# Planner of the last FFN: when slots are accounted for, how ties are broken, and the load times of the modulation tiles

A Trainium2 kernel in Tile, reviewed for correctness before it was run.

## The reference

~~~python
import jax, jax.numpy as jnp
from jax import lax
import numpy as np
D_MODEL = 2048
BATCH = 1
SEQ = 256
DEPTH = 1
CHUNK = 64
D_MIX = D_MODEL
D_MLSTM = D_MIX // 2
MLSTM_HEADS = 4
MLSTM_HEAD_DIM = D_MLSTM // MLSTM_HEADS
D_RGLRU = D_MIX - D_MLSTM
RG_BLOCKS = 8
RG_BLOCK_DIM = D_RGLRU // RG_BLOCKS
CONV_WIDTH = 4
RG_C = 8.0
D_FF = 5632
FFN_WEIGHT = 0.5
ALPHA = float((2 * DEPTH) ** 0.25)
BETA = float((8 * DEPTH) ** -0.25)
LN_EPS = 1e-5
N_SUBLAYERS = 3
IN_COLS = 4 * D_MLSTM + 2 * MLSTM_HEADS + 2 * D_RGLRU
kernel_name = "hybrid_mlstm_rglru_macaron_block"
def _layer_norm(x, gain=None, bias=None):
    xf = x.astype(jnp.float32)
    mu = xf.mean(-1, keepdims=True)
    var = jnp.square(xf - mu).mean(-1, keepdims=True)
    y = (xf - mu) * lax.rsqrt(var + LN_EPS)
    if gain is not None:
        y = y * gain.astype(jnp.float32) + bias.astype(jnp.float32)
    return y.astype(x.dtype)
def _swiglu(u, w13, w2):
    g, v = jnp.split(u @ w13, 2, axis=-1)
    return (jax.nn.silu(g) * v) @ w2
def _mlstm(q, k, v, i_pre, f_pre):
    B, S, H, Dh = q.shape
    nc = S // CHUNK
    def to_chunks(t):
        t = t.astype(jnp.float32).reshape((B, nc, CHUNK, H) + t.shape[3:])
        return jnp.moveaxis(jnp.moveaxis(t, 1, 0), 3, 2)
    qc = to_chunks(q)
    kc = to_chunks(k) * (Dh ** -0.5)
    vc = to_chunks(v)
    li = to_chunks(i_pre)
    lf = to_chunks(jax.nn.log_sigmoid(f_pre.astype(jnp.float32)))
    tri = jnp.tril(jnp.ones((CHUNK, CHUNK), dtype=bool))
    def step(carry, xs):
        C, n, m = carry
        qb, kb, vb, lib, lfb = xs
        b = jnp.cumsum(lfb, axis=-1)
        d = b[..., :, None] - b[..., None, :] + lib[..., None, :]
        d = jnp.where(tri, d, -jnp.inf)
        inter = b + m[..., None]
        m_t = jnp.maximum(inter, d.max(-1))
        w_intra = jnp.exp(d - m_t[..., None])
        w_inter = jnp.exp(inter - m_t)
        s = jnp.einsum('bhtd,bhsd->bhts', qb, kb) * w_intra
        num = (w_inter[..., None] * jnp.einsum('bhtd,bhde->bhte', qb, C)
               + jnp.einsum('bhts,bhse->bhte', s, vb))
        den = w_inter * jnp.einsum('bhtd,bhd->bht', qb, n) + s.sum(-1)
        h = num / jnp.maximum(jnp.abs(den), jnp.exp(-m_t))[..., None]
        b_last = b[..., -1]
        w_log = b_last[..., None] - b + lib
        m_new = jnp.maximum(b_last + m, w_log.max(-1))
        decay = jnp.exp(b_last + m - m_new)
        w_s = jnp.exp(w_log - m_new[..., None])
        C = decay[..., None, None] * C + jnp.einsum('bhs,bhsd,bhse->bhde', w_s, kb, vb)
        n = decay[..., None] * n + jnp.einsum('bhs,bhsd->bhd', w_s, kb)
        return (C, n, m_new), h
    init = (jnp.zeros((B, H, Dh, Dh), jnp.float32),
            jnp.zeros((B, H, Dh), jnp.float32),
            jnp.zeros((B, H), jnp.float32))
    _, hs = lax.scan(step, init, (qc, kc, vc, li, lf))
    hs = jnp.transpose(hs, (1, 0, 3, 2, 4)).reshape(B, S, H, Dh)
    return hs.astype(v.dtype)
def _causal_depthwise_conv(x, w, b):
    S = x.shape[1]
    xp = jnp.pad(x, ((0, 0), (CONV_WIDTH - 1, 0), (0, 0)))
    y = b
    for tap in range(CONV_WIDTH):
        y = y + xp[:, tap:tap + S] * w[tap]
    return y
def _rg_lru(x, wa, ba, wx, bx, lam):
    B, S, C = x.shape
    xb = x.reshape(B, S, RG_BLOCKS, RG_BLOCK_DIM)
    r = jax.nn.sigmoid(jnp.einsum('bsnd,nde->bsne', xb, wa).reshape(B, S, C) + ba)
    i = jax.nn.sigmoid(jnp.einsum('bsnd,nde->bsne', xb, wx).reshape(B, S, C) + bx)
    log_a = -RG_C * r.astype(jnp.float32) * jax.nn.softplus(-lam.astype(jnp.float32))
    a = jnp.exp(log_a)
    u = jnp.sqrt(-jnp.expm1(2.0 * log_a)) * (i * x).astype(jnp.float32)
    def combine(left, right):
        a1, b1 = left
        a2, b2 = right
        return a1 * a2, a2 * b1 + b2
    _, h = lax.associative_scan(combine, (a, u), axis=1)
    return h.astype(x.dtype)
def setup_inputs(seed: int = 0) -> dict:
    key = jax.random.key(seed)
    ks = jax.random.split(key, 24)
    nrm = jax.random.normal
    f32 = jnp.float32
    x = nrm(ks[0], (BATCH, SEQ, D_MODEL), f32)
    c = nrm(ks[1], (BATCH, D_MODEL), f32)
    w_ada = nrm(ks[2], (DEPTH, D_MODEL, N_SUBLAYERS * 3 * D_MODEL), f32) * D_MODEL ** -0.5
    b_ada = 0.01 * nrm(ks[3], (DEPTH, N_SUBLAYERS * 3 * D_MODEL), f32)
    ffn1_w13 = nrm(ks[4], (DEPTH, D_MODEL, 2 * D_FF), f32) * D_MODEL ** -0.5
    ffn1_w2 = nrm(ks[5], (DEPTH, D_FF, D_MODEL), f32) * (D_FF ** -0.5 * BETA)
    w_in = nrm(ks[6], (DEPTH, D_MODEL, IN_COLS), f32) * D_MODEL ** -0.5
    f_start = 4 * D_MLSTM + MLSTM_HEADS
    b_in = 0.01 * nrm(ks[7], (DEPTH, IN_COLS), f32)
    b_in = b_in.at[:, f_start:f_start + MLSTM_HEADS].add(
        jnp.linspace(3.0, 6.0, MLSTM_HEADS, dtype=f32))
    mlstm_norm_g = 1.0 + 0.02 * nrm(ks[8], (DEPTH, MLSTM_HEADS, MLSTM_HEAD_DIM), f32)
    rg_conv_w = nrm(ks[9], (DEPTH, CONV_WIDTH, D_RGLRU), f32) * CONV_WIDTH ** -0.5
    rg_conv_b = 0.01 * nrm(ks[10], (DEPTH, D_RGLRU), f32)
    rg_wa = nrm(ks[11], (DEPTH, RG_BLOCKS, RG_BLOCK_DIM, RG_BLOCK_DIM), f32) * RG_BLOCK_DIM ** -0.5
    rg_ba = 0.01 * nrm(ks[12], (DEPTH, D_RGLRU), f32)
    rg_wx = nrm(ks[13], (DEPTH, RG_BLOCKS, RG_BLOCK_DIM, RG_BLOCK_DIM), f32) * RG_BLOCK_DIM ** -0.5
    rg_bx = 0.01 * nrm(ks[14], (DEPTH, D_RGLRU), f32)
    a_pow = jax.random.uniform(ks[15], (DEPTH, D_RGLRU), f32, 0.9, 0.999)
    p = a_pow ** (1.0 / RG_C)
    rg_lambda = jnp.log(p) - jnp.log1p(-p)
    w_out = nrm(ks[16], (DEPTH, D_MIX, D_MODEL), f32) * (D_MIX ** -0.5 * BETA)
    ffn2_w13 = nrm(ks[17], (DEPTH, D_MODEL, 2 * D_FF), f32) * D_MODEL ** -0.5
    ffn2_w2 = nrm(ks[18], (DEPTH, D_FF, D_MODEL), f32) * (D_FF ** -0.5 * BETA)
    ln_g = 1.0 + 0.02 * nrm(ks[19], (DEPTH, N_SUBLAYERS, D_MODEL), f32)
    ln_b = 0.01 * nrm(ks[20], (DEPTH, N_SUBLAYERS, D_MODEL), f32)
    return {"x": x, "c": c, "w_ada": w_ada, "b_ada": b_ada,
            "ffn1_w13": ffn1_w13, "ffn1_w2": ffn1_w2,
            "w_in": w_in, "b_in": b_in, "mlstm_norm_g": mlstm_norm_g,
            "rg_conv_w": rg_conv_w, "rg_conv_b": rg_conv_b,
            "rg_wa": rg_wa, "rg_ba": rg_ba, "rg_wx": rg_wx, "rg_bx": rg_bx,
            "rg_lambda": rg_lambda, "w_out": w_out,
            "ffn2_w13": ffn2_w13, "ffn2_w2": ffn2_w2,
            "ln_g": ln_g, "ln_b": ln_b}
def reference(x, c, w_ada, b_ada, ffn1_w13, ffn1_w2, w_in, b_in, mlstm_norm_g,
              rg_conv_w, rg_conv_b, rg_wa, rg_ba, rg_wx, rg_bx, rg_lambda, w_out,
              ffn2_w13, ffn2_w2, ln_g, ln_b):
    B, S, _ = x.shape
    H, Dh = MLSTM_HEADS, MLSTM_HEAD_DIM
    for l in range(DEPTH):
        mod = (jax.nn.silu(c) @ w_ada[l] + b_ada[l]).reshape(B, N_SUBLAYERS, 3, D_MODEL)
        shift, scale, gate = mod[:, :, 0], mod[:, :, 1], mod[:, :, 2]
        def modulate(h, s):
            return _layer_norm(h) * (1.0 + scale[:, s, None, :]) + shift[:, s, None, :]
        y = _swiglu(modulate(x, 0), ffn1_w13[l], ffn1_w2[l])
        x = _layer_norm(ALPHA * x + FFN_WEIGHT * gate[:, 0, None, :] * y, ln_g[l, 0], ln_b[l, 0])
        u = modulate(x, 1)
        proj = u @ w_in[l] + b_in[l]
        q, k, v, o, i_pre, f_pre, x_rg, g_rg = jnp.split(
            proj, [D_MLSTM, 2 * D_MLSTM, 3 * D_MLSTM, 4 * D_MLSTM,
                   4 * D_MLSTM + H, 4 * D_MLSTM + 2 * H,
                   4 * D_MLSTM + 2 * H + D_RGLRU], axis=-1)
        h_m = _mlstm(q.reshape(B, S, H, Dh), k.reshape(B, S, H, Dh),
                     v.reshape(B, S, H, Dh), i_pre, f_pre)
        h_m = (_layer_norm(h_m) * mlstm_norm_g[l]).reshape(B, S, D_MLSTM) * jax.nn.sigmoid(o)
        x_rg = _causal_depthwise_conv(x_rg, rg_conv_w[l], rg_conv_b[l])
        h_r = _rg_lru(x_rg, rg_wa[l], rg_ba[l], rg_wx[l], rg_bx[l], rg_lambda[l])
        h_r = h_r * jax.nn.gelu(g_rg)
        y = jnp.concatenate([h_m, h_r], axis=-1) @ w_out[l]
        x = _layer_norm(ALPHA * x + gate[:, 1, None, :] * y, ln_g[l, 1], ln_b[l, 1])
        y = _swiglu(modulate(x, 2), ffn2_w13[l], ffn2_w2[l])
        x = _layer_norm(ALPHA * x + FFN_WEIGHT * gate[:, 2, None, :] * y, ln_g[l, 2], ln_b[l, 2])
    return x
_drawn_inputs = setup_inputs
def setup_inputs(seed=0):
    import zlib
    import numpy as np
    out = dict(_drawn_inputs(seed))
    spreads = {}
    factors = {'b_ada': 4.294,
     'mlstm_norm_g': 8.0,
     'rg_conv_b': 8.0,
     'rg_ba': 8.0,
     'rg_bx': 8.0,
     'ln_b': 2.912}
    for name, (base, spread) in spreads.items():
        noise = np.random.default_rng([zlib.crc32(name.encode()), seed]).standard_normal(out[name].shape)
        drawn = base * np.exp(spread * noise) if base else spread * noise
        out[name] = __import__('jax').numpy.asarray(drawn.astype(out[name].dtype))
    for name, factor in factors.items():
        out[name] = (out[name] * factor).astype(out[name].dtype)
    return out
~~~

## The kernel before

This version deadlocked:

~~~text
DeadlockException: Deadlock detected!
Tile lfw2_30P7_9655 (needed by I-9656, InstTensorTensor from kernel.py::293) is waiting for a slot of tag 'slot' of pool 'ph' (bufs=6); all of that tag's slots are held by ada135_9613, ht2_9598, rfw2_34_9459, ws1h_9289, yacc0_9114, yacc1_9106.
If the tiles on a line above must be live at the same time, raise bufs= for their tag or give some of them another tag.
  line 1729, in kernel: with tile.TileContext(nc, schedule_with_timeline_sim=True) as tc:
~~~

Parts that the change does not touch are left out, as marked.

~~~python
from contextlib import ExitStack, contextmanager
from itertools import chain
import numpy as np
import concourse.bass as bass
import concourse.tile as tile
from concourse import mybir
from concourse._compat import with_exitstack
from concourse.masks import make_identity
F32 = mybir.dt.float32
F32R = mybir.dt.float32r
AF = mybir.ActivationFunctionType
ALU = mybir.AluOpType
P = 128
D = 2048
S = 256
KT = D // P
NT = S // P
DFF = 5632
NFF = DFF // P
H = 4
DH = 256
CW = 4
RG_C = 8.0
ALPHA = float(2.0 ** 0.25)
EPS = 1e-5
GRP = 8
STAGES = (3, 4, 4, 5)
RAMP = 24
KEPT = 3
EARLY = ((0, 0), (0, 1), (1, 0), (1, 1))
RAMP_RATE = (1.0, 0.8, 1.0, 0.6)
FFN1_RATE = 0.88
MIX_RATE = 0.5
SLOT = 2176
DOUBLE = (2, 4, 6, 8)
HOLD = ("slot", "row")
BY_DMA = ("P2", "P3")
SUMMED = (1, 2, 3, 4, 5, 6, 7, 8, 9)
TURNED = ()
SOONER = True
ANY = ("raw", "lo", "slot", "row", "hi")
HIGH = ("hi", "raw", "lo", "slot", "row")
LOW = ("lo", "raw", "slot", "row", "hi")
ADA_AT = (0, 11, 20, 51, 90, 122, 132, 151, 185, 219, 255, 267, 299, 347, 385, 389)
S4 = "P1 t X t P5 X P6 P3 X P7 P2 G P4 G X V V"
S2 = "P1 t G t P5 G P6 P3 P7 V P2 P4 V"
S10 = "P1 t G t P5 X P6 P3 P2 P4 G X P7 V V"
D6 = "P1 t X t P5 P6 X P3 P7 X P2 P4 X P1 X P5 P6 X P3 P7 X P2 P4 X"
class Held:
    def __init__(self, tile):
        self.tile = tile
    def __getitem__(self, key):
        if isinstance(self.tile, list):
            p, t, c = key
            return self.tile[t][p, c]
        return self.tile[key]
class Place:
    def __init__(self, tags, make, ap=None):
        self.tags, self.make, self.ap = tags, make, ap
        self.left, self.end, self.also, self.whole, self.tag, self.asked = 0, None, [], None, None, False
    def __call__(self):
        if self.ap is None:
            self.ap = self.make(self.tag) if self.tag else self.make()
        return self.ap
class Step:
    def __init__(self, engine, dur, fn, moves):
        self.engine, self.dur, self.fn, self.moves = engine, dur, fn, moves
        self.before, self.after, self.order = set(), set(), set()
        self.places, self.takes = set(), []
        self.due = self.start = self.end = None
class Plan:
    GAP = {"T": 0.3, "V": 0.15, "A": 0.17, "G": 0.1, "Q": 0.0}
    LOADS = 8
    LAND, EACH, AHEAD = 5.6, 2.9, 16.0
    def __init__(self, room):
        self.room = room
        self.steps = []
        self.last, self.seen, self.seq = {}, {}, {}
        self.taken, self.gone = {t: 0 for t in room}, {t: [] for t in room}
        self.free = {e: 0.0 for e in "TVAGQ"}
        self.now = 0.0
    def place(self, tag, make, ap=None):
        tags = (tag,) if isinstance(tag, str) else tag
        p = Place(tags, (lambda _: make()) if isinstance(tag, str) else make, ap)
        if ap is not None and tags:
            p.tag, p.asked = tags[0], True
            self.taken[p.tag] += 1
        return p
    def part(self, whole, key, make):
        p = Place(None, make)
        p.whole = whole
        return p
    def early(self, tag, *times):
        self.gone[tag] = list(times)
    def op(self, engine, dur, fn, reads=(), writes=(), moves=0.0, seq=None, by=None, at=None):
        s = Step(engine, dur, fn, moves)
        s.by = None if by is None else self.now + by
        s.at = at
        if engine == "T":
            s.due = self.now
            self.now += dur
            seq = "T"
        if seq:
            if seq in self.seq:
                s.order.add(self.seq[seq])
            self.seq[seq] = s
        keys = [[k for x in ks for k in (x, *(x.also if isinstance(x, Place) else ()))] for ks in (reads, writes)]
        for k in keys[0]:
            if k in self.last:
                s.before.add(self.last[k])
        for k in keys[1]:
            s.before.update(self.seen.get(k, ()))
            if k in self.last:
                s.before.add(self.last[k])
        for k in keys[0]:
            self.seen.setdefault(k, []).append(s)
        for k in keys[1]:
            self.last[k], self.seen[k] = s, []
        s.before.discard(s)
        for k in (*keys[0], *keys[1]):
            p = k[0] if isinstance(k, tuple) else k
            if isinstance(p, Place):
                p = p.whole or p
                if p.tags and p not in s.places:
                    s.places.add(p)
                    p.left += 1
                    if not p.asked:
                        p.asked = True
                        s.takes.append(p)
        for b in s.before:
            b.after.add(s)
        self.steps.append(s)
        s.created = self.now
        return s
    def lasts(self, s):
        if s.moves:
            return self.LAND + (s.moves - 1.0) * self.EACH if s.moves > 1 else self.LAND
        return s.dur + self.GAP[s.engine]
    def choice(self, s):
        t, used, out = -99.0, {}, []
        for p in s.takes:
            best = None
            for tag in p.tags:
                n = used.get(tag, 0)
                spare = self.room[tag] - self.taken[tag] - len(self.gone[tag]) - n
                if spare > 0:
                    at = -99.0
                elif len(self.gone[tag]) > -spare:
                    at = sorted(self.gone[tag])[-spare]
                else:
                    continue
                if best is None or at < best[0]:
                    best = at, tag
            if best is None:
                return None
            t = max(t, best[0])
            used[best[1]] = used.get(best[1], 0) + 1
            out.append(best[1])
        return t, out
    def run(self):
        for s in reversed(self.steps):
            if s.engine == "T":
                continue
            due = [t.due - self.lasts(s) for t in s.after]
            if s.by is not None:
                due.append(s.by - s.dur)
            if s.at is not None:
                due.append(s.at + self.AHEAD)
            s.due = min(due) if due else s.created + 8.0
            if s.at is not None:
                s.due = max(s.due, s.at + self.AHEAD)
        self.settle()
        for s in sorted(self.steps, key=lambda s: s.start):
            s.fn()
    def settle(self):
        left = {s: len(s.before) + len(s.order) for s in self.steps}
        then = {}
        for s in self.steps:
            for o in s.order:
                then.setdefault(o, []).append(s)
        ready = [s for s in self.steps if not left[s]]
        owed = sorted((s for s in self.steps if s.takes and s.at is None), key=lambda s: s.due)
        mover, rest = -20.0, len(self.steps)
        while rest:
            cands = {}
            loads = 0
            for s in sorted(ready, key=lambda s: s.due):
                if s.engine == "Q":
                    if loads == self.LOADS:
                        continue
                    loads += 1
                t = max([self.free[s.engine], *(b.start + b.dur if b.engine == s.engine and not b.moves else b.end for b in s.before),
                         *(b.start for b in s.order)])
                got = self.choice(s)
                if got is None:
                    continue
                if s.engine == "Q" and s.takes and len(s.takes[0].tags) > 1:
                    spare = sum(self.room[t] - self.taken[t] for t in s.takes[0].tags)
                    first = 0
                    for o in owed:
                        if o.due >= s.due:
                            break
                        first += o is not s and len(o.takes[0].tags) > 1
                    if spare <= first:
                        continue
                t = max(t, got[0])
                if s.engine == "Q":
                    t = max(t, s.due - self.AHEAD)
                cands.setdefault(s.engine, []).append((t, s))
            if not cands:
                raise ValueError("no step can go")
            limit, e = min(((t + s.dur, e) for e, c in cands.items() for t, s in c), key=lambda v: v[0])
            t, s = min(((t, s) for t, s in cands[e] if t < limit or t + s.dur <= limit), key=lambda v: (v[1].due, v[0]))
            s.start = t
            self.free[e] = t + s.dur
            if s.moves:
                mover = max(mover + s.moves * self.EACH, t + self.LAND + (s.moves - 1.0) * self.EACH)
                s.end = mover
            else:
                s.end = t + s.dur + self.GAP[e]
            if s.takes:
                for p, tag in zip(s.takes, self.choice(s)[1]):
                    p.tag = tag
                    if self.room[tag] - self.taken[tag] - len(self.gone[tag]) <= 0:
                        self.gone[tag].remove(min(self.gone[tag]))
                    self.taken[tag] += 1
                if s in owed:
                    owed.remove(s)
            for p in s.places:
                p.left -= 1
                p.end = max(p.end or 0.0, s.end)
                if not p.left:
                    self.taken[p.tag] -= 1
                    self.gone[p.tag].append(p.end)
            ready.remove(s)
            rest -= 1
            for o in (*s.after, *then.get(s, ())):
                left[o] -= 1
                if not left[o]:
                    ready.append(o)
@with_exitstack
def block_kernel(ctx: ExitStack, tc: tile.TileContext, a: dict, out: bass.AP):
    nc = tc.nc
    cst = ctx.enter_context(tc.tile_pool(name="cst", bufs=1))
    big = ctx.enter_context(tc.tile_pool(name="big", bufs=1))
    wp = ctx.enter_context(tc.tile_pool(name="wp", bufs=1))
    psp = ctx.enter_context(tc.tile_pool(name="psp", bufs=8, space=bass.MemoryType.PSUM))
    sm = ctx.enter_context(tc.tile_pool(name="sm", bufs=4))
    ph = ctx.enter_context(tc.tile_pool(name="ph", bufs=1))
    def slot(name, dtype=F32):
        return ph.tile([P, SLOT], dtype, tag="slot", bufs=6, name=name)
    def spare():
        return [slot(w, F32R)[:, 0:2048] for w in ("sh", "sl")]
    def bank(name):
        return psp.tile([P, 512], F32, tag="ps", name=name)
    wide = [False]
    n_raw = [1]
    def raw_tile(name):
        n_raw[0] += wide[0]
        if wide[0] and n_raw[0] % 3 == 0:
            return slot(name)[:, 0:D]
        return wp.tile([P, 2048], F32, tag="raw", bufs=4, name=name)
    credit = [0.0, 0.0]
    fine = [False]
    def load(src, name, into=None, raw=None):
        tick()
        raw = raw or raw_tile("r" + name)
        queue().dma_start(raw, src)
        return raw, name, into
    def split(tile, act, low):
        raw, name, into = tile
        hi, lo = into() if into else [wp.tile([P, 2048], F32R, tag=w, bufs=3, name=w[0] + name) for w in ("hi", "lo")]
        step = 512 if fine[0] else 2048
        cols = [slice(c, c + step) for c in range(0, 2048, step)]
        for w in cols:
            act.copy(cut(hi, w), like(raw[:, w], hi))
        for w in cols:
            low.tensor_sub(cut(lo, w), like(raw[:, w], lo), cut(hi, w).bitcast(F32))
        return hi, lo
    split_now = split
    def load_w(src, name, into=None):
        return split(load(src, name, into), nc.scalar, nc.vector)
    def cut(t, w):
        return t[:, w] if len(t.shape) == 2 else t[:, w.start // P:w.stop // P, :]
    def like(ap, t):
        return ap if len(t.shape) == 2 else ap.rearrange("p (a b) -> p a b", b=P)
    class Pinned:
        def __init__(self, engine):
            self.engine = engine
            self.last = None
        def __getattr__(self, op):
            def issue(*args, **kw):
                self.last = getattr(self.engine, op)(*args, **kw)
                tc.keep_in_program_order(self.last)
                return self.last
            return issue
    V, A, G, T, Q = (Pinned(e) for e in (nc.vector, nc.scalar, nc.gpsimd, nc.tensor, nc.sync))
    def queue():
        return Q if wide[0] else nc.sync
    @contextmanager
    def behind():
        with ExitStack() as stack:
            for e in (V, A, G):
                stack.enter_context(tc.issue_after(e.last.ins))
            yield
    ident = cst.tile([P, P], F32, name="ident")
    make_identity(nc, ident)
    mhalf = cst.tile([P, 1], F32, name="mhalf")
    nc.gpsimd.memset(mhalf, -0.5)
    def rows_of(ps, col):
        for k in range(4):
            T.matmul(ps[:, k * P:(k + 1) * P], col[:, k:k + 1].to_broadcast([P, P]), ident, start=True, stop=True)
    def idle(ps, n):
        for _ in range(n):
            T.matmul(ps[:, 0:P], ident, ident, start=True, stop=True)
    def row_tile(name):
        return big.tile([P, D], F32, tag="row", bufs=2, name=name)
    scb = row_tile("scb")
    sc = cst.tile([P, KT], F32, name="sc")
    nc.scalar.dma_start(sc, a["c"])
    nc.scalar.activation(sc, sc, AF.Silu)
    c_rows = [bank(f"pc{n}") for n in range(4)]
    idle(c_rows[3], 9)
    for n in range(4):
        rows_of(c_rows[n], sc[:, 4 * n:4 * n + 4])
    def tokens(name):
        return big.tile([P, NT, D], F32, tag="x", name=name)
    x = Held(tokens("x0"))
    u2 = big.tile([P, KT, 2, S], F32R, name="u2")
    uh, ul = u2[:, :, 0, :], u2[:, :, 1, :]
    badac = cst.tile([P, 3, 3, KT], F32, name="badac")
    adac = cst.tile([P, 3, 3, KT], F32, name="adac")
    modc = adac[:, :, 0:2, :]
    gate = Held(row_tile("gate0"))
    dr = ctx.enter_context(tc.tile_pool(name="dr", bufs=1, space=bass.MemoryType.DRAM))
    rowd = dr.tile([KT, P], F32, name="rowd")
    xd = dr.tile([P, NT, D], F32, name="xd")
    todo = list(enumerate(_ada_tiles()))
    def ada_tile(vec=nc.vector, parts=1, raw=None):
        i, (s, j, kt) = todo.pop(0)
        raw = raw_tile(f"ada{i}") if raw is None else raw
        base = badac[:, s, j, kt:kt + 1]
        cs = [slice(n * D // parts, (n + 1) * D // parts) for n in range(parts)]
        for c in cs:
            queue().dma_start(raw[:, c], a["w_ada"][i][:, c])
        for n, c in enumerate(cs):
            to = adac[:, s, j, kt:kt + 1] if n == parts - 1 else sc[:, n:n + 1]
            vec.tensor_tensor_reduce(raw[:, c], raw[:, c], scb[:, c], 1.0, base, ALU.mult, ALU.add, to)
            base = to
    def ada_until(s, j, kt):
        while any(key == (s, j, kt) for _, key in todo):
            ada_tile(V if wide[0] else nc.vector)
    def tick():
# ... lines 354 to 357 left out
    def gate_rows(s, weight):
        ps = bank(f"adag{s}")
        nc.tensor.transpose(ps[0:KT, 0:P], adac[:, s, 2, :], ident)
        row = sm.tile([KT, P], F32, tag="grow", bufs=1, name=f"grow{s}")
# ... lines 362 to 366 left out
    def rstd_of(var, name):
        v = sm.tile([P, 1], F32, tag="ve", name="ve" + name)
        nc.gpsimd.tensor_scalar_add(v, var, EPS)
        r = sm.tile([P, 1], F32, tag="rs", name="rs" + name)
        nc.gpsimd.tensor_tensor(r, v, mhalf, op=ALU.pow)
        return r
    def modulate(s, ns, k0, k, act=nc.scalar, vec=nc.vector, kept=None):
        for kt in range(k0, k0 + k, 2):
# ... lines 375 to 380 left out
            u = sm.tile([P, 2, S], F32, tag="u", bufs=2, name=f"u{s}_{kt}")
# ... lines 382 to 439 left out
    def residual(s, t, n, y, sts, add=None):
        c = slice(n * 512, (n + 1) * 512)
        g = sm.tile([P, 512], F32, tag="gy", bufs=2, name=f"gy{s}{t}{n}")
# ... lines 443 to 449 left out
    def rstd_in_order(var, nm, sign=1.0):
        v = sm.tile([P, 1], F32, tag="ve", name="ve" + nm)
        G.tensor_scalar(v, var, sign, EPS, op0=ALU.mult, op1=ALU.add)
        r = sm.tile([P, 1], F32, tag="rs", name="rs" + nm)
        G.tensor_tensor(r, v, mhalf, op=ALU.pow)
        return r
    def boundary(s, ps, hls, order, mm, sts, following, gated=False):
        cs = [slice(c, c + 512) for c in range(0, D, 512)]
        ready = ()
        if following:
            tiles, nm, ready, in_slots, fill, has_time, turn_at = following
            fw = {k: load(tiles[k], f"{nm}{k}", spare if k in in_slots else None) for k in ready}
        g, b = ln_rows(s)
        if following:
            late = [k for k in range(4) if k not in ready]
            fw.update((k, load(tiles[k], f"{nm}{k}")) for k in late)
            sbt = sm.tile([P, 2], F32, tag="sb", bufs=1, name=f"sb{s}")
            sb, sbs = sbt[:, 0:1], sbt[:, 1:2]
        def products(t):
            for n in order[t]:
                if (t, n) not in ps:
                    ps[t, n] = bank(f"tl{s}{t}{n}")
                end = mm(ps[t, n], t, n)
            return end
        def take(t, n):
            gy = ps[t, n]
            if not gated:
                gy = sm.tile([P, 512], F32, tag="gy", bufs=2, name=f"gy{s}{t}{n}")
# ... lines 478 to 483 left out
        def norm(t, early={}):
            mv = sm.tile([P, 2], F32, tag="mv", name=f"mvp{s}{t}")
            V.bn_aggr(mv, sts[t].rearrange("p a b -> p (a b)"))
            r = rstd_in_order(mv[:, 1:2], f"p{s}{t}")
            sq = sums[t] = sm.tile([P, 2, 4], F32, tag="sq", bufs=2, name=f"sq{s}{t}")
            if early:
                nm_ = sm.tile([P, 2], F32, tag="nb", name=f"nbn{s}{t}")
                A.mul(nm_[:, 0:1], mv[:, 0:1], -1.0)
                diag = sm.tile([P, 512], F32, tag="gy", bufs=2, name=f"dm{s}{t}")[:, 0:P]
# ... lines 493 to 500 left out
            for n in sorted(range(4), key=lambda n: n in early):
                c = cs[n]
                if following:
                    V.scalar_tensor_tensor(x[:, t, c], x[:, t, c], r, b[:, c], op0=ALU.mult, op1=ALU.add,
                                           accum_out=sq[:, 0, n:n + 1])
                    junk = sm.tile([P, 512], F32, tag="gy" if t else "u", bufs=2, name=f"junk{s}{t}{n}")
# ... lines 507 to 512 left out
            if following:
                tot = tots[t] = sm.tile([P, 4], F32, tag="tot", bufs=2, name=f"tot{s}{t}")
# ... lines 515 to 519 left out
                nm_ = sm.tile([P, 2], F32, tag="nb", name=f"nbn{s}{t}")
# ... lines 521 to 535 left out
        def u_of(t, pt, k, u=None, js=range(4)):
            if u is None:
                u = sm.tile([P, 4, P], F32, tag="u", bufs=2, name=f"u{s}{t}_{k}")
# ... lines 539 to 553 left out
        def place(name):
            return [wp.tile([P, 2048], F32R, tag=w, bufs=3, name=w[0] + name) for w in ("hi", "lo")]
# ... lines 556 to 563 left out
        def takes(t, ns):
            for n in ns:
                yield from take(t, n)
        def run(steps, m=100):
            for _ in range(m):
                if next(steps, steps) is steps:
                    return
        mrb, sums, tots = {}, {}, {}
# ... lines 572 to 575 left out
        products(0)
        for k in ready:
            fw[k] = split(fw[k], nc.scalar, V)
        run(takes(0, order[0]))
        end = products(1)
        if not following:
            run(norm(0))
            with tc.issue_after(end.ins):
                for n in early:
                    T.matmul(early[n], ident, x[:, 1, cs[n]], start=True, stop=False)
            run(takes(1, order[1]))
            run(norm(1, early))
            return
# ... lines 589 to 591 left out
        one = norm(0)
        other = chain(takes(1, order[1]), norm(1))
        left = [3 * len(order[1]) + 9]
        def go(m):
            run(other, m)
            left[0] -= m
        hl = {**fw, **{k: place(f"{nm}{k}") for k in late}}
        raw_of = {k: fw[k][0] for k in late}
# ... lines 600 to 624 left out
        us[0] = sm.tile([P, 4, P], F32, tag="u", bufs=2, name=f"u{s}0_0")
# ... lines 626 to 633 left out
        for k in (1, 2, 3):
            us[k] = u_of(0, pt[k], k, un.get(k))
            if k not in late:
# ... lines 637 to 640 left out
                mov_u(ps0, fw[k], k, 0, False, False, both=not has_time)
        go(left[0] - 1)
        if has_time:
            for k in ready:
                u_low(0, us[k], k)
        high(raw_of[late[0]], hl[late[0]], 1, 3)
# ... lines 647 to 652 left out
        n_of(1, n1, 2, False)
        whole = [(ps0, raw_of[k], k, j, False, k == 3 and j == 3) for k in late for j in range(4)]
        whole += [(nps, raws[k], k, j, k == fill[0] and j == 0, False) for k in fill for j in range(4)]
        for i, (ps, raw, k, j, first, last) in enumerate(whole):
            if has_time and i == turn_at:
                for n in ready:
                    mov_low(ps0, fw[n], n, 0)
            for n in {turn_at: (0,), turn_at + 1: (1, 3)}.get(i, ()):
# ... lines 661 to 673 left out
        mov_u(ps1, hl[1], 1, 1, False, False)
        two = len(late) > 1
        if two:
            high(raw_of[late[1]], hl[late[1]], 0, 1)
# ... lines 678 to 709 left out
    def new_stats(s):
        return [sm.tile([P, 4, 6], F32, tag="sts", bufs=2, name=f"sts{s}{t}") for t in range(NT)]
    def ffn(s, w13, w2, start, following):
# ... lines 713 to 736 left out
        def swiglu(b, t, g, v):
            sg = sm.tile([P, 512], F32, tag="u", bufs=2, name=f"sg{s}{b}{t}")
# ... lines 739 to 763 left out
        def ramp(ns):
# ... lines 765 to 768 left out
            for st, k in enumerate(STAGES):
                credit[:] = 0.0, RAMP_RATE[st]
                first, last = st == 0, st == len(STAGES) - 1
                if last:
                    new_h(0)
# ... lines 774 to 787 left out
                def products(b, p, pss, j0, j1, pe=nc.tensor):
                    order = [(t, j) for t in range(NT) for j in range(j0, j1)]
                    for t, j in order if b or p else sorted(order, key=lambda tj: tj[1]):
                        tk = slice(t * P, (t + 1) * P)
                        i = (2 * b + p) * k + j
# ... lines 793 to 800 left out
                if first:
# ... lines 802 to 810 left out
                    us = sm.tile([P, 2, S], F32, tag="u", bufs=2, name="u0_0"), sm.tile([P, 2, S], F32, tag="u", bufs=2, name="u0_2")
# ... lines 812 to 815 left out
                    def cast_u(kt):
                        u = us[kt // 2][:, kt % 2, :]
                        A.copy(uh[:, kt, :], u)
                        V.tensor_sub(ul[:, kt, :], u, uh[:, kt, :].bitcast(F32))
                    def whole(b, p, j):
                        i = 2 * b + p
                        for t in range(NT):
# ... lines 823 to 832 left out
                    for g in EARLY:
                        whole(*g, 0)
                    for kt, spot in ((1, free), (2, None)):
                        ada_tile(V, 2)
# ... lines 837 to 840 left out
                        for g in EARLY:
                            end = whole(*g, kt)
                    credit[:] = -RAMP_RATE[0], RAMP_RATE[0]
                    wide[0] = True
                    tile_of(3)
                for b in range(RAMP // 4):
                    for p in range(2):
                        if b == RAMP // 4 - 1 and p == (k > 2) and not last:
                            k1 = k0 + k
                            tile_of(3 * k - 1)
                            wide[0] = st < len(STAGES) - 2
                            ahead = load(a["w13_r"][n_w + 3 * k], f"ra{n_w + 3 * k}")
                            unsplit = [] if first else None
# ... lines 854 to 907 left out
        def g2(gi):
            grp = groups[gi]
            hth, htl = hts[gi]
            nk = len(grp) // 4
            for n in range(4):
                c = slice(n * 512, (n + 1) * 512)
# ... lines 914 to 940 left out
        g2(0)
        for gi in range(2, len(groups)):
            g1(gi)
            if gi == len(groups) - 2:
                ada_until(s, 2, KT - 1)
                gate_rows(s, 0.5)
                credit[0] -= 2.0
            if gi == len(groups) - 1:
                credit[:] = 0.0, 0.0
                g2_kept(gi - 1)
            else:
                g2(gi - 1)
                if gi == len(groups) - 2:
                    for t in range(NT):
                        for n in range(4):
                            residual(s, t, n, yacc[t][:, n * 512:(n + 1) * 512], None)
        ada_until(s + 1, 1, KT - 1)
        hth, htl = hts[len(groups) - 1]
        credit[:] = 0.0, 0.0
        fine[0] = True
# ... lines 961 to 963 left out
    def last_ffn(s, w13, w2):
# ... lines 965 to 976 left out
        makers = {"raw": lambda n, d: wp.tile([P, 2048], d, tag="raw", bufs=4, name=n),
                  "hi": lambda n, d: wp.tile([P, 2048], d, tag="hi", bufs=3, name=n),
                  "lo": lambda n, d: wp.tile([P, 2048], d, tag="lo", bufs=3, name=n),
                  "row": lambda n, d: big.tile([P, D], d, tag="row", bufs=2, name=n),
# ... lines 981 to 991 left out
        def tmp_place(tag, name):
            return place(tag, lambda: sm.tile([P, 512], F32, tag=tag, bufs=2, name=name))
# ... lines 994 to 1086 left out
        def in_x():
            both = place("x", lambda: big.tile([P, 2, KT, P], F32R, tag="x", name="ws0"))
# ... lines 1089 to 1101 left out
        def x_tiles(kgs, ns):
            if not yacc:
                yacc.extend(slot_place(f"yacc{t}") for t in range(NT))
            for n in ns:
# ... lines 1106 to 1116 left out
                yield
        def fast_group(b, quads, xs, steps, then={}):
            i = 8 * b
            single = quads == 1
# ... lines 1121 to 1123 left out
            u = uh, ul
            def part(key, hl, h, k0, t, first, last, again=False):
                if first and key not in ps or (key == "1" and first):
                    ps[key] = bank_place(f"f{key}{b}")
                p = ps[key]
                act = (lambda: u) if h is u else (lambda: hl_of(h))
                pe(12, lambda: mov_t(p(), hl_of(hl), *act(), k0, t, first, last, T, skip_group_check=again),
                   [*hl, *(tokens_of(k0, t) if h is u else h)], [p])
            def normal(key, hl, h, k0, t):
                seen[key] = n = seen.get(key, 0) + 1
                part(key, hl, h, k0, t, n == 1, n == uses[key])
            def raw(q, k, to=None):
                n = f"fw{s}_{b}{2 * q + k}"
                return load(w13[i + 2 * q + k], n, to and to(n))
            def add(to, *more):
                for m in more:
                    op("V", 0.62, lambda m=m: V.tensor_add(to(), to(), m()), reads=[to, m], writes=[to], by=3.0)
            def keep(key, tag, q, bk="1"):
                p = ps[bk]
                if q == 0:
                    f[key] = to = tmp_place(tag, f"f{key}{s}{b}")
                    op("A", 0.5, lambda: A.copy(to(), p()), reads=[p], writes=[to], by=3.0)
                else:
                    add(f[key], p)
            def end(w, q):
                done[w] = done.get(w, 0) + 1
                if w == "P1":
                    keep("1", "u", q)
                elif w == "P6":
                    keep("2", "gy", q)
                elif w == "P7":
                    keep("3", "u", q)
                    if q:
                        add(f["5"], f["3"])
                elif w == "P5" and q == quads - 1:
                    keep("5", "gy", 0, "5")
                elif w == "P3" and q:
                    add(f["2"], f["5"], ps["3"])
                elif w == "V" and q:
                    add(f["2"], ps["5"])
                    add(f["5"], ps["1"])
                for t, (key, g, v, first, last) in enumerate((("2", "1", "2", "P1", "P3"), ("4", "3", "5", "P7", "P7"))):
                    if ("g", t) not in made and seen.get(key) == uses[key] and done.get(first) == quads:
                        made.add(("g", t))
                        add(f[g], ps[key])
                        op("A", 0.52, lambda to=f[g]: A.activation(to(), to(), AF.Silu), reads=[f[g]], writes=[f[g]], by=5.0)
                    if ("g", t) in made and t not in made and done.get("V" if single else last) == (2 if single else quads):
# ... lines 1171 to 1210 left out
            def products(w, q, hl):
                ku = 8 * q
                if w == "P1":
                    part("1", hl, u, ku, 0, True, True)
                elif w == "P5":
                    normal("5", hl, ws[q], 12, 0)
                elif w == "P6":
                    part("1", hl, ws[q], 0, 0, False, True, True)
                elif w == "P3" and single:
                    part("5", hl, ws[q], 4, 0, False, False, True)
                elif w == "P3":
                    normal("3", hl, ws[q], 4, 0)
                elif w == "P7":
                    part("1", hl, ws[q], 8, 0, False, True, True)
                elif w == "P2":
                    normal("2", hl, u, ku + 4, 0)
                elif w == "P4":
                    normal("4", hl, u, ku + 4, 1)
                elif w == "G":
                    for t in range(NT):
                        normal("24"[t], hl, u, 8 + 4 * q, t)
                elif w == "V":
                    for t in range(NT):
                        part("51"[t], hl, u, 8 + 4 * q, t, False, q == 1, True)
            count = {}
            for w in steps.split():
                if w == "X":
                    next(xs)
                elif w == "t":
                    turn()
                else:
# ... lines 1242 to 1254 left out
        def gate_row():
            ps, row = bank_place(f"adag{s}"), place(None, lambda: sm.tile([KT, P], F32, tag="grow", bufs=1, name=f"grow{s}"))
# ... lines 1257 to 1265 left out
        plain_group(0, passed)
        for at in ADA_AT:
            ada(at)
        scaled_x()
# ... lines 1270 to 1274 left out
        for b in range(2, n_b - 1, 2):
# ... lines 1276 to 1279 left out
            if b in DOUBLE:
                if len(ws) == 1:
                    ws.append(sums(1, in_places))
                fast_group(b, 2, xs, D6)
# ... lines 1284 to 1310 left out
        def gated(k, by):
# ... lines 1312 to 1316 left out
            for h in into:
                h.also = [("u", 2 * (k - 1) + i, t) for i in range(2) for t in range(NT)]
            hls[k] = [h() for h in split(p, "", into, by - plan.now)]
        def first_tiles():
# ... lines 1321 to 1366 left out
    bq = cst.tile([P, 33], F32, name="bq")
    rgp = cst.tile([P, 8, 8], F32, name="rgp")
    spt = cst.tile([P, 5, 8], F32, name="spt")
# ... lines 1370 to 1377 left out
    def mixer(following):
# ... lines 1379 to 1393 left out
        def brow(src, c, name):
            r = sm.tile([P, 512], F32, tag="gy", bufs=2, name=name)
# ... lines 1396 to 1417 left out
        hl = wp.tile([P, 2048], F32R, tag="hi", bufs=3, name="hif").rearrange("p (a b) -> p a b", b=P)
# ... lines 1419 to 1430 left out
        gcol = sm.tile([P, 64], F32, tag="gcol", bufs=1, name="gcol")[:, 0:8]
        emc = sm.tile([P, 8], F32, tag="emc", bufs=1, name="emc")
# ... lines 1433 to 1471 left out
        def recurrence():
            for n in range(0, 8, 2):
# ... lines 1474 to 1478 left out
                sq = sm.tile([P, 2, S], F32, tag="u", bufs=2, name=f"sq{n}")
# ... lines 1480 to 1486 left out
        def rg_out():
            for n in range(0, 8, 2):
                b = slice(n, n + 2)
                t2 = sm.tile([P, 2, S], F32, tag="u", bufs=2, name=f"t2{n}")
# ... lines 1491 to 1539 left out
        def head_out(h, dw):
            for t in range(NT):
# ... lines 1542 to 1546 left out
                rd = sm.tile([P, 1], F32, tag="rd", name="rd" + nm)
# ... lines 1548 to 1551 left out
                st = sm.tile([P, 6], F32, tag="hst", name="hst" + nm)
                nc.vector.bn_stats(st, pn[:, 0:DH])
                mv = sm.tile([P, 2], F32, tag="hmv", name="hmv" + nm)
                nc.vector.bn_aggr(mv, st)
                ve = sm.tile([P, 1], F32, tag="hve", name="hve" + nm)
# ... lines 1557 to 1583 left out
        for h in range(H):
            qt_ = sm.tile([P, 2, S], F32, tag="u", bufs=2, name=f"qt{h}")
# ... lines 1586 to 1607 left out
        fine[0] = True
        order = ((2, 3, 0, 1), (2, 0, 3, 1))
        hls = {k: load_w(a["w_out"][k * 4 + 3], f"wo3{k}", {1: rows(8), 3: spare}.get(k)) for k in order[0]}
        def last(ps, t, n):
            for i, k in enumerate(order[t]):
                ah, al = (uh, ul) if k < 2 else (rh, rl)
                mov_t(ps, hls[k], ah, al, k % 2 * 4, t, i == 0, i == 3)
        boundary(s, {}, hls, ((3,), (3,)), last, sts, following)
    def start():
# ... lines 1617 to 1629 left out
        for t in range(NT):
            st = sm.tile([P, 4, 6], F32, tag="st", name=f"stx{t}")
            for n in range(4):
                V.bn_stats(st[:, n, :], x[:, t, n * 512:(n + 1) * 512])
            mv = sm.tile([P, 2], F32, tag="mv", name=f"mvx{t}")
            V.bn_aggr(mv, st.rearrange("p a b -> p (a b)"))
            r = rstd_of(mv[:, 1:2], f"x{t}")
            nb = sm.tile([P, 1], F32, tag="nb", name=f"nbx{t}")
# ... lines 1638 to 1676 left out
def _layout(x, c, w_ada, b_ada, ffn1_w13, ffn1_w2, w_in, b_in, mlstm_norm_g, rg_conv_w, rg_conv_b, rg_wa, rg_ba,
# ... lines 1678 to 1691 left out
    for k in STAGES:
        t = w[k0:k0 + k].transpose(1, 3, 2, 0, 4).reshape(P, -1, k, 512)
        n = 0 if k0 else len(EARLY)
        t = np.concatenate([t[:, :n].transpose(0, 2, 1, 3).reshape(P, -1, 512), t[:, n:].reshape(P, -1, 512)], 1)
        tiles.append(t.reshape(P, -1, 2048).transpose(1, 0, 2))
# ... lines 1697 to 1701 left out
    for j in range(2):
        wif[:, 32 * j:32 * j + 4] = w[:, 4096 + 4 * j:4100 + 4 * j]
        bif[32 * j:32 * j + 4] = b[4096 + 4 * j:4100 + 4 * j]
    order = [slice(4104, 5128), slice(5128, 6152), slice(1024, 2048), slice(0, 1024)]
    o["w_s"] = np.concatenate([_cols(wif)] + [_cols(np.ascontiguousarray(w[:, r])) for r in order])
    o["b_s"] = _chan(np.concatenate([bif] + [b[r] for r in order]))
    o["w_vo"] = np.concatenate([
        _rows(np.ascontiguousarray(w[:, r])).transpose(1, 0, 2, 3).reshape(8, P, 2048)
# ... lines 1710 to 1720 left out
def kernel(**inputs):
# ... lines 1722 to 1725 left out
    aps = {k[3:]: nc.dram_tensor(k, v.shape, mybir.dt.from_np(v.dtype), kind="ExternalInput").ap()
           for k, v in arrays.items()}
    o = nc.dram_tensor("out_dram", (S, D), F32, kind="ExternalOutput").ap()
# ... lines 1729 to 1733 left out
~~~

## The change

The last feed-forward sublayer is laid out by `Plan`, which simulates five engines and the buffer tags, then emits every step in order of its planned start. The change makes every later user of a place start no earlier than the step that takes its slot in the plan, so planned slot lifetimes match those that Tile sees. Ties between ready steps are now broken by creation order, so the same plan comes out of every build. The sixteen load times in `ADA_AT` are retuned for the new plan.

~~~diff
--- before.py
+++ after.py
@@ -40,9 +40,9 @@
 SOONER = True
 ANY = ("raw", "lo", "slot", "row", "hi")
 HIGH = ("hi", "raw", "lo", "slot", "row")
 LOW = ("lo", "raw", "slot", "row", "hi")
-ADA_AT = (0, 11, 20, 51, 90, 122, 132, 151, 185, 219, 255, 267, 299, 347, 385, 389)
+ADA_AT = (0, 20, 31, 51, 95, 122, 132, 151, 185, 203, 219, 267, 299, 347, 389, 400)
 S4 = "P1 t X t P5 X P6 P3 X P7 P2 G P4 G X V V"
 S2 = "P1 t G t P5 G P6 P3 P7 V P2 P4 V"
 S10 = "P1 t G t P5 X P6 P3 P2 P4 G X P7 V V"
 D6 = "P1 t X t P5 P6 X P3 P7 X P2 P4 X P1 X P5 P6 X P3 P7 X P2 P4 X"
@@ -56,9 +56,9 @@
         return self.tile[key]
 class Place:
     def __init__(self, tags, make, ap=None):
         self.tags, self.make, self.ap = tags, make, ap
-        self.left, self.end, self.also, self.whole, self.tag, self.asked = 0, None, [], None, None, False
+        self.left, self.end, self.also, self.whole, self.tag, self.asked, self.taker = 0, None, [], None, None, False, None
     def __call__(self):
         if self.ap is None:
             self.ap = self.make(self.tag) if self.tag else self.make()
         return self.ap
@@ -125,11 +125,16 @@
                     s.places.add(p)
                     p.left += 1
                     if not p.asked:
                         p.asked = True
+                        p.taker = s
                         s.takes.append(p)
+                    elif p.taker:
+                        s.order.add(p.taker)
+        s.order.discard(s)
         for b in s.before:
             b.after.add(s)
+        s.rank = len(self.steps)
         self.steps.append(s)
         s.created = self.now
         return s
     def lasts(self, s):
@@ -183,9 +188,9 @@
         mover, rest = -20.0, len(self.steps)
         while rest:
             cands = {}
             loads = 0
-            for s in sorted(ready, key=lambda s: s.due):
+            for s in sorted(ready, key=lambda s: (s.due, s.rank)):
                 if s.engine == "Q":
                     if loads == self.LOADS:
                         continue
                     loads += 1
~~~

## The check

The check is the build for the chip, then a run in the instruction-level simulator with its race detector on. The run must end, and the outputs must be finite and agree with the reference within bounds. The ways it can end:

A. it passes
B. a data race: two accesses to the same memory (SBUF, PSUM or DRAM) that nothing orders, a PSUM bank conflict among them
C. a semaphore race: a wait that different increments can meet, or an increment or clear that is not ordered with a wait and can change what the wait sees
D. deadlock or hang: instructions wait on each other for ever, whether the build finds the cycle, the simulator stops, or the run times out
E. NaN or inf turns up in an output or on the way
F. wrong values: finite, but they differ from the reference by more than the check allows
G. a read of memory that was never written or still holds another tile's data, or an access out of bounds
H. the build refuses the kernel: no space, an operand or instruction that the hardware rules do not allow, or a check of the builder such as low-precision accumulation
I. the chip stops the program with an error

## The review, before the run

**Slot accounting (highest risk).** In the old message, six tiles hold `slot` while `lfw2_30P7` needs a seventh.
- The plan charges a slot only in the step whose `s.takes` holds the place, which is the first step created that names it.
- Steps writing different parts of one place share no key, so a later-created part could start before the taker.
- `p()` then makes the tile, and Tile gives it a slot at that earlier write. The plan still counts the slot as free. `ht2`, first written shortly before the stuck tile, fits this if its parts are separate steps.

`elif p.taker: s.order.add(p.taker)` closes that gap. `settle` takes `*(b.start for b in s.order)` into the start time. At equal starts, the stable `sorted(self.steps, key=lambda s: s.start)` keeps the earlier-created taker first. So the taker is always emitted first.

**Is the plan then sufficient?**
- A place goes into `gone` only when `p.left` is zero, with `p.end` the largest end of its users. A new taker starts no earlier than the `gone` time it uses, so each slot is a chain of disjoint intervals.
- Every user of an old tile starts before that tile's end, so it is emitted before the next taker.
- With `Pinned` engines in program order, a release depends only on earlier instructions. By induction no slot wait closes a cycle among the planned steps.
- Settling out of time order does no harm. A later-settled step sees only the remaining `gone` times and waits for those.

**Graph bookkeeping.**
- A taker may sit in both `before` and `order` of a step. `left` counts both, and `(*s.after, *then.get(s, ()))` decrements twice. Balanced.
- The new edges run from earlier to later creation, so they add no dependency cycle. `s.order.discard(s)` guards self edges.
- A part resolves through `p = p.whole or p`, so it gets its whole's taker.
- Places made with `ap` have `asked` true and `taker` None, and get no edge. Places with no tags are skipped by `if p.tags`.

**Determinism.** `s.after` is a set, so the order of `ready` could vary between processes. Sorting by `(s.due, s.rank)` is total. `gone` is used only through `sorted` and `min`, so the set order of `s.places` does not matter. `owed` is sorted from the list `steps`.

**Planner starvation.** The extra edges could in principle lead to `raise ValueError("no step can go")`. Due times ignore `order`, so a taker may have a late due. That affects priority and time. The `spare <= first` guard still holds a load back to keep room for steps in `owed` with an earlier due. The plan is now reproducible, and the retuned times suggest it was run.

**`ADA_AT`.** There are sixteen entries before and after, one per `KT` tile of the last gate. They are times, not indices. 400 gives a due of 416, and `gate_row` should wait through its reads of the reduced columns. Index 135 is the eighth tile, still at 151.

**Data order.** RAW, WAR and WAW edges come from `last` and `seen`, which are untouched. Emission respects them, and Tile derives semaphores from the emitted order. No arithmetic, layout, dtype or PSUM start flag changes. Moving a reduction in time does not change its operands.

**Memory.** No new tile, tag or `bufs` appears, so space is unchanged. Nothing is read that was not written before, since a reader has its writer in `before`.

**Least trusted place.** Any hidden step whose `fn` touches a place missing from its `reads` or `writes` would live longer than planned. That could bring back a slot deadlock. The visible `op` calls name what they touch, and the old failure is explained without such a step.

Chances: A 0.81, B 0.02, C 0.01, D 0.08, E 0.01, F 0.02, G 0.01, H 0.03, I 0.01.
Forecast: A

## The result

The version passed the check. It also gave the right result on a Trainium2 chip.

## Why

**What the old run shows.** The waiter is `lfw2_30P7_9655`, needed by `I-9656`. The six holders carry lower numbers, from 9106 to 9613. Tile 9655 stands beside `I-9656`, which suggests one running counter. If so, all six holders were created before the waiter, and none had been released when the waiter needed its slot. The waiter thus waits for earlier tiles, and a use that frees one of them must lie behind the waiter in emitted order, or depend on something that does.

**Why a sound plan cannot end that way.** `settle` moves a place into `gone` only when `p.left` is zero, with `p.end` the latest end of its users. A new taker starts no earlier than the release time that `choice` gave it. Every old user therefore starts before the new taker, and `sorted(self.steps, key=lambda s: s.start)` emits it first. `Pinned` keeps its engines in that order. This argument does not depend on `ADA_AT` or on ties. The old deadlock therefore points to a gap in the accounting, or to a step outside it.

**The gap that the code shows.** A slot is charged at the step whose `takes` lists the place, the first one created. A later-created writer of another part need not share a key with it, and then `before` gives no edge. If that writer was planned earlier, the tile got its slot in Tile while the plan still counted the slot as free. The change closes this with `elif p.taker: s.order.add(p.taker)`. The start time then includes `*(b.start for b in s.order)`. At equal starts the stable sort keeps the taker first, because it was created first.

**The counts.** `left` adds `len(s.before) + len(s.order)`. The release loop walks `(*s.after, *then.get(s, ()))`. A taker present in both sets is counted twice and released twice. Had the edge been added after `left` was taken, or left out of `then`, a step would have run too early or never become ready. The new edges point from earlier to later creation, so they close no cycle. `s.order.discard(s)` looks redundant, since a place already in `s.places` is skipped.

**Ties.** `s.after` is a set of objects with no defined order. Sorting by `s.due` alone left steps of equal due in whatever order they entered `ready`. With `(s.due, s.rank)` the order is total. It also decides which eight loads count against `LOADS`.

**Data.** The dependencies from `last` and `seen` are unchanged, as are the operands and pool sizes. The new `ADA_AT` still has sixteen entries, and in the printed lines a step's `at` value enters the plan through `s.due`.

**What is not settled.** Three things changed together, and no printed run has some of them without the others. No run of the edge alone, the retuned times alone or the tie rule alone is shown. The message does not say which holder the plan had counted as free. Retuned times could have hidden a gap without closing it, and the passing run by itself cannot tell these apart. Many `op` calls stand in lines left out, so a step that omits a place from its keys cannot be excluded by reading.

## On a chip

A simulator pass, though its check includes PSUM bank conflicts, does not show how accesses overlap in time on a chip: the Trainium skill's page "PSUM — Partial Sum Buffer" says that two engines colliding on one bank and quadrant raise an error, that colliding reads mostly return wrong data, and that colliding writes are mostly dropped. For this version the reported chip run, which gave the right result, closes that for the run made.

## The review in hindsight

The forecast was right. The deciding step was: "Every user of an old tile starts before that tile's end, so it is emitted before the next taker." Together with the new edge to the taker, it makes each slot a chain of disjoint intervals, so no slot wait can close a cycle as long as every step names the places that it touches, the plan does not hand on the slot of a tile that is used after the plan, and the engines keep the emitted order.

Two steps were weaker than they read. The words "the retuned times suggest it was run" answer the risk of `raise ValueError("no step can go")` in part by how the change looks; no printed line shows that the extra edges cannot starve the planner. And "the old failure is explained without such a step" goes too far. The explanation through `ht2` was conditional on its parts being separate steps, which the printed lines do not show, and the message does not name the holder at fault.

## What to carry to other kernels

When a kernel plans its own slot use, check that the step charged with a slot is also the first to be emitted among all steps that write the tile, because Tile gives the slot at the first write. Where dependencies are kept per part, check that writers of separate parts have an ordering edge to that step, since data dependencies alone may give none. When a change closes an accounting gap and retunes times as well, a pass does not show which of the two removed the deadlock.
